# A change to a kernel

A Trainium2 kernel in Tile. Each change is traced through the code before it is run; then its result is given, and at the end why.

## The inputs

From the reference program:

~~~python
D_MODEL = 1024
BATCH = 1
SEQ = 256
DEPTH = 1
N_MIXERS = 3
N_MEM = 256
MIX_WIDTH = (3 * D_MODEL) // 4
XATTN_HEADS = 4
XATTN_WIDTH = D_MODEL - MIX_WIDTH
XATTN_HEAD_DIM = XATTN_WIDTH // XATTN_HEADS
CAT_WIDTH = MIX_WIDTH + XATTN_WIDTH
S5_GROUP = 16
S5_GROUPS = MIX_WIDTH // S5_GROUP
S5_STATE = 64
S5_DT_MIN = 1e-3
S5_DT_MAX = 1e-1
S5_IN = MIX_WIDTH
ML_HEADS = 4
ML_QK = MIX_WIDTH // 2
ML_DQK = ML_QK // ML_HEADS
ML_DV = MIX_WIDTH // ML_HEADS
ML_CONV = 4
ML_CHUNK = 64
ML_IN = 2 * ML_QK + 2 * MIX_WIDTH + 2 * ML_HEADS
RET_HEADS = 4
RET_QK = MIX_WIDTH // 2
RET_DQK = RET_QK // RET_HEADS
RET_DV = MIX_WIDTH // RET_HEADS
RET_CHUNK = 128
RET_IN = 2 * RET_QK + 2 * MIX_WIDTH
ROPE_BASE = 10000.0
N_EXPERTS = 32
TOP_K = 4
D_EXPERT = D_MODEL
SWIGLU_LIMIT = 7.0
SWIGLU_ALPHA = 1.702
MOE_BLOCK = 256
DEEPNORM_ALPHA = (2.0 * DEPTH) ** 0.25
DEEPNORM_BETA = (8.0 * DEPTH) ** -0.25
LN_EPS = 1e-5
kernel_name = 'hybrid_s5_mlstm_retention_moe_deepnorm'
~~~

The reference program's inputs, by name, type and shape:

~~~text
x: float32 [1, 256, 1024]
mem: float32 [1, 256, 1024]
positions: int32 [1, 256]
mem_w_k: float32 [1024, 256]
mem_w_v: float32 [1024, 256]
l0_w_in: float32 [1024, 1024]
l0_s5_a_re: float32 [48, 64]
l0_s5_a_im: float32 [48, 64]
l0_s5_log_dt: float32 [48]
l0_s5_b_re: float32 [48, 64, 16]
l0_s5_b_im: float32 [48, 64, 16]
l0_s5_c_re: float32 [48, 16, 64]
l0_s5_c_im: float32 [48, 16, 64]
l0_s5_d: float32 [768]
l0_s5_w_glu: float32 [768, 768]
l0_s5_b_glu: float32 [768]
l1_w_in: float32 [1024, 2568]
l1_ml_conv_q: float32 [4, 384]
l1_ml_conv_k: float32 [4, 384]
l1_ml_b_i: float32 [4]
l1_ml_b_f: float32 [4]
l1_ml_norm_g: float32 [768]
l2_w_in: float32 [1024, 2560]
l2_ret_norm_g: float32 [768]
l3_w_in: float32 [1024, 1024]
l3_s5_a_re: float32 [48, 64]
l3_s5_a_im: float32 [48, 64]
l3_s5_log_dt: float32 [48]
l3_s5_b_re: float32 [48, 64, 16]
l3_s5_b_im: float32 [48, 64, 16]
l3_s5_c_re: float32 [48, 16, 64]
l3_s5_c_im: float32 [48, 16, 64]
l3_s5_d: float32 [768]
l3_s5_w_glu: float32 [768, 768]
l3_s5_b_glu: float32 [768]
w_out: float32 [1, 1024, 1024]
ln1_g: float32 [1, 1024]
ln1_b: float32 [1, 1024]
ln2_g: float32 [1, 1024]
ln2_b: float32 [1, 1024]
router_w: float32 [1, 1024, 32]
router_b: float32 [1, 32]
exp_w_gu: float32 [1, 32, 1024, 2048]
exp_b_gu: float32 [1, 32, 2048]
exp_w_down: float32 [1, 32, 1024, 1024]
exp_b_down: float32 [1, 32, 1024]
~~~

## The kernel

This version passes the check below. Parts that the changes do not touch are left out, as marked.

~~~python
import math
from contextlib import ExitStack
import concourse.bass as bass
import concourse.tile as tile
from concourse import mybir
from concourse.masks import make_identity
from concourse._compat import with_exitstack
F32 = mybir.dt.float32
I32 = mybir.dt.int32
U32 = mybir.dt.uint32
AF = mybir.ActivationFunctionType
ALU = mybir.AluOpType
AX = mybir.AxisListType
P = 128
D = 1024
NT = 256
KT = D // P
MIX = 768
NG, NS, NH = 48, 64, 16
Q, NC = 8, 32
NE = 32
CAP = 64
ALPHA = 2.0 ** 0.25
LN_EPS = 1e-5
MISS = 8192.0
NBIG = 22
# ... lines 27 to 32 left out
RND = 12582912.0
# ... lines 34 to 64 left out
    dbg=lambda name, ap: None,
):
    nc = tc.nc
    V, S, PE, G, SP = nc.vector, nc.scalar, nc.tensor, nc.gpsimd, nc.sync
    keep = ctx.enter_context(tc.tile_pool(name="keep", bufs=1))
    big = ctx.enter_context(tc.tile_pool(name="big", bufs=NBIG))
    psum = ctx.enter_context(tc.tile_pool(name="psum", bufs=8, space=bass.MemoryType.PSUM))
    dram = ctx.enter_context(tc.tile_pool(name="dram", bufs=1, space=bass.MemoryType.DRAM))
    pre = ExitStack()
    prep = pre.enter_context(tc.tile_pool(name="pre", bufs=1))
    def big_tile(name):
        return big.tile([P, 2048], F32, tag="big", name=name)
    def bank(name):
        return psum.tile([P, 512], F32, tag="ps", name=name)
    def small(name, shape=(P, NG), dt=F32):
        return prep.tile(list(shape), dt, tag=name, name=name)
    def keep_t(name, shape, dt=F32):
        return keep.tile(list(shape), dt, tag=name, name=name)
    last_of = {}
    def pin(ins):
        key = (ins.ins.engine, id(nc.cur_bb.bb))
        if key in last_of:
            tc.add_manual_dep(
                ins.ins, last_of[key],
                mybir.DependencyInfo(mybir.DependencyClass.NoSync, mybir.DependencyReason.DATA), reason="order",
            )
        last_of[key] = ins.ins.name
        return ins
    class Ordered:
        def __init__(self, eng):
            self.eng = eng
        def __getattr__(self, name):
            f = getattr(self.eng, name)
            return f if name == "dma_start" else lambda *a, **k: pin(f(*a, **k))
    S = Ordered(S)
    V = Ordered(V)
    def mm(o, lhsT, rhs, start, stop, shared=False):
        pin(PE.matmul(o, lhsT, rhs, start=start, stop=stop, skip_group_check=shared))
    def tr(o, in_, idn=None):
        pin(PE.transpose(o, in_, ident if idn is None else idn))
    def tt(o, x0, x1, op, eng=None):
        return (eng or V).tensor_tensor(out=o, in0=x0, in1=x1, op=op)
    def ts(o, x0, s1, op0, s2=None, op1=ALU.bypass, eng=None):
        return (eng or V).tensor_scalar(out=o, in0=x0, scalar1=s1, scalar2=s2, op0=op0, op1=op1)
    def stt(o, x0, s, x1, op0, op1):
        return V.scalar_tensor_tensor(out=o, in0=x0, scalar=s, in1=x1, op0=op0, op1=op1)
    ones = keep_t("ones", (P, P))
    V.memset(ones, 1.0)
    ident = keep_t("ident", (P, P))
    make_identity(nc, ident)
    def busy(n):
        ps = bank("busy") if n else None
        for _ in range(n):
            mm(ps[:, 0:P], ones, ones, True, True)
# ... lines 119 to 128 left out
    x_sb = big_tile("x_sb").rearrange("p (i d) -> p i d", i=2)
# ... lines 130 to 164 left out
    for hf, eng in ((0, V.tensor_copy), (1, S.copy)):
# ... lines 166 to 184 left out
    dbg("@xT", None)
    def transposed(name, src):
        t = big_tile(name).rearrange("p (k n) -> p k n", k=KT)
        for i in range(2):
            for k4 in range(2):
                ps = bank(f"{name}{i}{k4}")
                for k in range(4):
                    kt = 4 * k4 + k
                    tr(ps[:, P * k : P * k + P], src[:, i, kt * P : (kt + 1) * P])
                S.copy(t[:, 4 * k4 : 4 * k4 + 4, i * P : (i + 1) * P], ps.rearrange("p (k n) -> p k n", k=4))
        return t
# ... lines 196 to 214 left out
    def together(*chains):
        chains = list(chains)
        while chains:
            chains = [c for c in chains if next(c, chains) is not chains]
    dt, mag, tmp = small("dt"), small("mag"), small("tmp")
    den, num, co_re, co_im = small("den"), small("num"), small("co_re"), small("co_im")
    def denominator():
        yield tt(den, lam_re, lam_re, ALU.mult)
        yield tt(tmp, lam_im, lam_im, ALU.mult)
        yield tt(den, den, tmp, ALU.add)
        yield V.reciprocal(den, den)
    together(dve_exp(dt, par[:, 2, :], "ea"), denominator())
    ang, kf, r1, r2, sgn = small("ang"), small("kf"), small("r1"), small("r2"), small("sgn")
    sn, cs, kh, dl = small("sn"), small("cs"), small("kh"), small("dl")
    def series(o, coef, last):
        yield ts(o, r2, coef[-1], ALU.mult)
        for ck in coef[-2:0:-1]:
            yield stt(o, o, ck, r2, ALU.add, ALU.mult)
        yield stt(o, o, coef[0], last, ALU.add, ALU.mult)
# ... lines 234 to 244 left out
        for _ in range(6):
# ... lines 246 to 252 left out
    def sign():
        for _ in range(3):
            yield
        yield ts(kh, kf, 0.5, ALU.mult, RND, ALU.add)
        yield ts(kh, kh, RND, ALU.subtract, -2.0, ALU.mult)
        yield tt(kh, kh, kf, ALU.add)
        yield tt(kh, kh, kh, ALU.mult)
        yield ts(sgn, kh, -2.0, ALU.mult, 1.0, ALU.add)
    def magnitude():
        yield tt(dl, dt, lam_re, ALU.mult)
        yield from dve_exp(mag, dl, "eb")
    together(angle(), sign(), magnitude())
    def cmul(o_re, o_im, x_re, x_im, y_re, y_im, t1, t2):
        tt(t1, x_re, y_re, ALU.mult)
        tt(t2, x_im, y_im, ALU.mult)
        tt(o_re, t1, t2, ALU.subtract)
        tt(t1, x_re, y_im, ALU.mult)
        tt(t2, x_im, y_re, ALU.mult)
        tt(o_im, t1, t2, ALU.add)
# ... lines 272 to 286 left out
    for n in (1, 2, 4):
        top = [apw[:, k, n : n + 1, :].to_broadcast([P, n, NG]) for k in range(2)]
        cmul(
            apw[:, 0, n + 1 : 2 * n + 1, :], apw[:, 1, n + 1 : 2 * n + 1, :],
            apw[:, 0, 1 : n + 1, :], apw[:, 1, 1 : n + 1, :], top[0], top[1], t1[:, 0:n, :], t2[:, 0:n, :],
        )
    tab = [bank("tab0")[:, 0 : (Q + 1) * NG], bank("tab1")[:, 0 : (Q + 1) * NG]]
    S.copy(tab[0], apw[:, 0].rearrange("p k g -> p (k g)"))
    S.mul(tab[1], apw[:, 1].rearrange("p k g -> p (k g)"), sga)
    tab = [t.rearrange("p (k g) -> p g k", g=NG) for t in tab]
    ca, cb = mats(
        "cab", lambda h: rawc[:, h].rearrange("g q p -> g (q p)"),
        lambda o, v: S.mul(o, v, sgc), lambda o, v, pq: S.mul(o, v, sgc[pq]),
    )
    ca_pad = pad[1]
    G.memset(ca_pad[:, 768:784], 0.0)
    bbt = big_tile("bbt")
    bba, bbb = (bbt[:, 768 * k : 768 * k + 768].rearrange("p (g h) -> p g h", h=NH) for k in range(2))
    tt(bba, ba, co_re.unsqueeze(2).to_broadcast([P, NG, NH]), ALU.mult)
    tt(ba, bb_, co_im.unsqueeze(2).to_broadcast([P, NG, NH]), ALU.mult)
    tt(bba, bba, ba, ALU.add)
    for q in range(2):
        S.copy(bbb[64 * q : 64 * q + 64], bba[64 - 64 * q : P - 64 * q])
    dbg("apw", apw)
    dbg("@M1A", None)
    ptmp = [big_tile(f"ptmp{k}") for k in range(2)]
    def power(name, j, k0, m):
        gs = slice(16 * j, 16 * j + 16)
        o = big_tile(name)
        for dst, mat, tb in ((o, m[0], tab[0]), (ptmp[j % 2], m[1], tab[1])):
            tt(
                dst.rearrange("p (g k h) -> p g k h", g=16, k=Q),
                mat[:, gs, :].unsqueeze(2).to_broadcast([P, 16, Q, NH]),
                tb[:, gs, k0 : k0 + Q].unsqueeze(3).to_broadcast([P, 16, Q, NH]), ALU.mult,
            )
        tt(o, o, ptmp[j % 2], ALU.add, G)
        return [o[:, P * g : P * g + P] for g in range(16)]
    m1p = sum((power(f"m1p{j}", j, 0, (bba, bbb)) for j in range(3)), [])
    dbg("@LD", None)
# ... lines 326 to 331 left out
    for kt in range(KT):
        for q in range(6):
            mm(
                ups[q // 2][:, NT * (q % 2) : NT * (q % 2) + NT], win[kt][:, P * q : P * q + P], xT[:, kt, :],
                kt == 0 and q % 2 == 0, kt == KT - 1, True,
            )
    ut = big_tile("ut")[:, 0:1536].rearrange("p (q s c) -> p q s c", q=6, s=Q)
    for b in range(3):
        S.copy(
            ut[:, 2 * b : 2 * b + 2].rearrange("p q s c -> p q c s"),
            ups[b].rearrange("p (q c s) -> p q c s", q=2, s=Q),
        )
    ud = dram.tile([MIX, NT], F32, tag="ud", name="ud")
# ... lines 345 to 354 left out
    def proj(name, o, lhs_of, rhs_of):
        ps = bank(name)
        for q in range(2):
            for kt in range(KT):
                mm(ps[:, NT * q : NT * q + NT], lhs_of(q, kt), rhs_of(q, kt), kt == 0, kt == KT - 1)
        S.copy(o, ps.rearrange("p (q n) -> p q n", q=2))
    proj("qps", xqT, lambda q, kt: win[kt][:, MIX + P * q : MIX + P * q + P], lambda q, kt: xT[:, kt, :])
    dbg("@M1B", None)
    m1t = []
    for j in range(3):
        t = big_tile(f"m1t{j}")
        for g4 in range(4):
            ps = bank(f"m1tp{j}{g4}")
            for n in range(4):
                tr(ps[:, P * n : P * n + P], m1p[16 * j + 4 * g4 + n])
            S.copy(t[:, 512 * g4 : 512 * g4 + 512], ps)
        m1t += [t[:, P * g : P * g + P] for g in range(16)]
    dbg("@W", None)
# ... lines 373 to 376 left out
    for a in range(2):
        pa = slice(64 * a, 64 * a + 64)
        for o, src in ((cv[pa, 0], cs), (cv[pa, 1], sn), (mv_[pa], mag)):
            G.tensor_copy(o, src[pa].rearrange("p (r a) -> p a r", a=2)[:, a])
    e_, f_ = small("e_", (P, 2, 24)), small("f_", (P, 2, 24))
    r8 = small("r8", (P, 24, NC))
# ... lines 383 to 388 left out
    def cmul4(o_re, o_im, x_re, x_im, y_re, y_im, t):
        yield tt(t[0], x_re, y_re, ALU.mult)
        yield tt(t[1], x_im, y_im, ALU.mult)
        yield tt(t[2], x_re, y_im, ALU.mult)
        yield tt(t[3], x_im, y_re, ALU.mult)
        yield tt(o_re, t[0], t[1], ALU.subtract)
        yield tt(o_im, t[2], t[3], ALU.add)
    def sq(o, i_):
        return cmul4(o[:, 0], o[:, 1], i_[:, 0], i_[:, 1], i_[:, 0], i_[:, 1], s4)
    for o, i_ in ((e_, cv), (f_, e_), (e_, f_)):
        together(sq(o, i_))
# ... lines 400 to 402 left out
    while n < NC:
        b_ = [cur[:, q].unsqueeze(2).to_broadcast([P, 24, n]) for q in range(2)]
        together(
            cmul4(
                wre[:, :, n : 2 * n], wim[:, :, n : 2 * n], wre[:, :, 0:n], wim[:, :, 0:n], b_[0], b_[1],
                [u[:, :, 0:n] for u in us],
            ),
            sq(nxt, cur) if 2 * n < NC else iter(()),
        )
        n, cur, nxt = 2 * n, nxt, cur
    for _ in range(3):
        tt(mv_, mv_, mv_, ALU.mult)
    G.tensor_copy(r8, mv_.unsqueeze(2).to_broadcast([P, 24, NC]))
    G.memset(r8[:, :, 0], 0.0)
    dbg("@K", None)
# ... lines 418 to 421 left out
    for b in range(3):
        ps = bank(f"kb{b}")
        for l in range(4):
            for j in range(4):
                g = 12 * j + 4 * b + l
                mm(
                    ps[32 * j : 32 * j + 32, P * l : P * l + P], ca_pad[:, NH * g : NH * g + 2 * NH], m1p[g],
                    l == 0, True, True,
                )
        S.copy(kr[:, b, :], ps)
    for b in range(3):
        ps = bank(f"kc{b}")
        for l in range(4):
            tr(ps[:, P * l : P * l + P], kr[:, b, P * l : P * l + P])
        S.copy(
            k_sb.rearrange("p (j l) h -> p l j h", j=4)[:, 4 * b : 4 * b + 4],
            ps.rearrange("p (l j h) -> p l j h", l=4, j=4)[:, :, :, 0:NH],
# ... lines 439 to 441 left out
    kd = dram.tile([48, row], F32, tag="kd", name="kd")
    SP.dma_start(kd[:, 0 : 7 * 256].rearrange("r (k n) -> r k n", k=7), zt.unsqueeze(1).to_broadcast([48, 7, 256]))
    tj = []
    for j in range(3):
# ... lines 446 to 453 left out
        SP.dma_start(t, bass.AP(tensor=kj.tensor, offset=kj.offset, ap=[[256, Q], [row, NH], [1, 2048]]))
# ... lines 455 to 458 left out
    dbg("@KM", None)
    proj("kps", kT, lambda q, kt: wk[:, kt, P * q : P * q + P], lambda q, kt: memT[:, kt, :])
    wr = keep_t("wr", (P, KT, NE))
    SP.dma_start(wr, router_w[0].rearrange("(k p) n -> p k n", p=P))
    bgu = keep_t("bgu", (2 * NE, D))
    for b in range(2):
        SP.dma_start(bgu[NE * b : NE * b + NE, :], b_gu[0, :, D * b : D * b + D])
    dbg("@SM", None)
    scores = []
    for i in range(2):
        sc = [bank(f"sc{i}{e}") for e in range(2)]
        for h2 in range(2):
            for e in range(2):
                pe = slice(64 * e, 64 * e + 64)
                mm(
                    sc[e][:, NT * h2 : NT * h2 + NT], xqT[pe, h2, i * P : (i + 1) * P], kT[pe, h2, :],
                    True, True, True,
                )
        scores.append(sc)
    dbg("@SIN", None)
    s_in = big_tile("s_in")[:, 0:1536].rearrange("p (l n) -> p l n", l=6)
    for r2 in range(3):
        ps = bank(f"sip{r2}")
        for rr in range(2):
            for a in range(2):
                for j in range(4):
                    gl = 2 * (2 * r2 + rr) + a
                    mm(
                        ps[32 * j : 32 * j + 32, 256 * rr : 256 * rr + 256]
                        .rearrange("p (q a s) -> p a q s", q=2, a=2)[:, a],
                        u_sb[:, 12 * j + gl, :], m1t[12 * j + gl].rearrange("p (q s) -> p q s", q=2),
                        rr == 0 and a == 0, True, True,
                    )
        S.copy(s_in[:, 2 * r2 : 2 * r2 + 2, :], ps.rearrange("p (l n) -> p l n", l=2))
    svt = big_tile("sv")
    sv = [svt[:, 768 * q : 768 * q + 768] for q in range(2)]
    for q in range(2):
        dst = sv[q].rearrange("p (j l c) -> p l j c", j=4, l=6)
        for l0, l1 in ((0, 4), (4, 6)):
            ps = bank(f"stp{q}{l0}")
            for n in range(l1 - l0):
                tr(ps[:, P * n : P * n + P], s_in[:, l0 + n, P * q : P * q + P])
            S.copy(dst[:, l0:l1], ps[:, 0 : P * (l1 - l0)].rearrange("p (l j c) -> p l j c", j=4, c=NC))
    dbg("@M2A", None)
    m2 = sum((power(f"m2{j}", j, 1, (ca, cb)) for j in range(3)), [])
    dbg("@SMb", None)
    prob = big_tile("prob").rearrange("p (i h m) -> p i h m", i=2, h=4)
    for i, sc in enumerate(scores):
        mx, sm = small(f"mx{i}", (P, 4)), small(f"sm{i}", (P, 4))
        for e in range(2):
# ... lines 509 to 513 left out
        for hd in range(4):
            S.activation(
                prob[:, i, hd, :], sc[hd % 2][:, NT * (hd // 2) : NT * (hd // 2) + NT], AF.Exp,
                bias=mx[:, hd : hd + 1], scale=0.125, accum_out=sm[:, hd : hd + 1],
            )
        V.reciprocal(sm, sm)
# ... lines 520 to 527 left out
    r8f = r8.rearrange("p r c -> p (r c)")
    for o, x0, x1, op in ((g_re, s_re, s_im, ALU.add), (g_im, s_im, s_re, ALU.subtract)):
        tt(ta, x0, w_re, ALU.mult)
        tt(tb, x1, w_im, ALU.mult)
        tt(ta, ta, tb, op)
        V.tensor_tensor_scan(out=o, data0=r8f, data1=ta, initial=0.0, op0=ALU.mult, op1=ALU.add)
# ... lines 534 to 536 left out
    def load_wo(k2):
        t = big_tile(f"wo{k2}").rearrange("p (k n) -> p k n", k=2)
        if k2 == 3:
            SP.dma_start(t, w_out[0, MIX:D, :].rearrange("(k p) n -> p k n", p=P))
        elif k2 < 2:
            SP.dma_start(t, ov[0:P, 2 * k2 : 2 * k2 + 2, :])
        else:
            op = ov[P:192].rearrange("r (q e) n -> e r q n", e=2)
            for e in range(2):
                SP.dma_start(t[64 * e : 64 * e + 64], op[e])
        return [t[:, 0, :], t[:, 1, :]]
    wo += load_wo(3)
    dbg("@SC2", None)
# ... lines 550 to 552 left out
    def most(t):
        return t.rearrange("p (r c) -> p r c", c=NC)[:, :, 0 : NC - 1]
    for q, y0, y1, op in ((0, w_re, w_im, ALU.subtract), (1, w_im, w_re, ALU.add)):
        tt(most(ta), most(g_re), most(y0), ALU.mult)
        tt(most(tb), most(g_im), most(y1), ALU.mult)
        for a in range(2):
            pa = slice(64 * a, 64 * a + 64)
            tt(xv[64 * q : 64 * q + 64, a, :, 1:NC], most(ta)[pa], most(tb)[pa], op)
    dbg("@VM", None)
    proj("vmp", vm, lambda q, kt: memT[:, kt, P * q : P * q + P], lambda q, kt: wv[:, kt, :])
    dbg("@LGL", None)
    wgl = []
    gv = w_glu.rearrange("(j r) n -> r j n", r=192)
    for k2 in range(3):
        t = big_tile(f"wgl{k2}")[:, 0:1536].rearrange("p (k n) -> p k n", k=2)
        if k2 < 2:
            SP.dma_start(t, gv[0:P, 2 * k2 : 2 * k2 + 2, :])
        else:
            gp = gv[P:192].rearrange("r (q e) n -> e r q n", e=2)
            for e in range(2):
# ... lines 573 to 577 left out
    for i in range(2):
        for m in range(2):
            ps = bank(f"pTp{i}{m}")
            for hd in range(4):
                tr(ps[:, P * hd : P * hd + P], prob[:, i, hd, m * P : (m + 1) * P])
            S.copy(pT[:, m, :, i * P : (i + 1) * P], ps.rearrange("p (h n) -> p h n", h=4))
    pv = bank("pv")
    for h2 in range(2):
        for m in range(2):
            for e in range(2):
                hd = 2 * h2 + e
                mm(
                    pv[64 * e : 64 * e + 64, NT * h2 : NT * h2 + NT], vm[:, m, 64 * hd : 64 * hd + 64],
                    pT[:, m, hd, :], m == 0 and h2 == 0, m == 1, True,
                )
    S.copy(ymem, pv.rearrange("p (q n) -> p q n", q=2))
    for k2 in range(3):
        wo += load_wo(k2)
# ... lines 596 to 598 left out
    def out_mem(i):
        for hf in range(2):
            for q in range(2):
                mm(yp[i][hf], cat[q][:, i * P : (i + 1) * P], wo[q][:, 512 * hf : 512 * hf + 512], q == 0, False)
    out_mem(1)
    dbg("@Yt", None)
    yb = [bank(f"yb{b}") for b in range(3)]
    def y_out(gl, j):
        return yb[gl // 4][32 * j : 32 * j + 32, P * (gl % 4) : P * (gl % 4) + P]
    for gl in range(12):
        for j in range(4):
            mm(
                y_out(gl, j).rearrange("p (t h) -> p t h", h=NH), u_sb[:, 12 * j + gl, :], tj[12 * j + gl],
                gl % 4 == 0, False, True,
            )
    dbg("@Yx", None)
    for gl in range(12):
        for j in range(4):
            mm(
                y_out(gl, j), xs[:, 12 * j + gl, :], m2[12 * j + gl],
                False, True, True,
            )
    dbg("@GEL", None)
# ... lines 622 to 633 left out
    for t4 in range(2):
        ts_ = slice(4 * t4, 4 * t4 + 4)
        ps = bank(f"yTa{t4}")
        for t in range(4):
            tr(ps[:, P * t : P * t + P], yg[:, 4 * t4 + t, 0:8, :].rearrange("p g h -> p (g h)"))
        (S.copy if t4 else V.tensor_copy)(yT_v[:, ts_, 0:4, :], ps.rearrange("p (t q c) -> p t q c", t=4, q=4))
    for t4 in range(2):
        ts_ = slice(4 * t4, 4 * t4 + 4)
        ps = bank(f"yTb{t4}")
        for t in range(4):
            tr(ps[0:64, P * t : P * t + P], yg[:, 4 * t4 + t, 8:12, :].rearrange("p g h -> p (g h)"))
        for e, eng in ((0, V.tensor_copy), (1, S.copy)):
            eng(
                yT_v[64 * e : 64 * e + 64, ts_, 4:6, :],
                ps[0:64, :].rearrange("p (t q e c) -> p e t q c", t=4, q=2, e=2)[:, e],
            )
    bgp = bank("bgp")
    tr(bgp[:, 0:6], bg6, ident[0:6, 0:6])
    bglu = small("bglu", (P, 6))
    V.tensor_copy(bglu, bgp[:, 0:6])
    tr(bgp[:, 8:24], gl16, ident[0:16, 0:16])
    gcol, wg, rb2 = small("gcol", (P, 16)), keep_t("wg", (P, KT, NE)), keep_t("rb2", (1, NE))
    V.tensor_copy(gcol, bgp[:, 8:24])
    tt(wg, wr, gcol[:, 0:KT].unsqueeze(2).to_broadcast([P, KT, NE]), ALU.mult, G)
    rbp = bank("rbp")
    for kt in range(KT):
        mm(rbp[0:1, 0:NE], gcol[:, KT + kt : KT + kt + 1], wr[:, kt, :], kt == 0, False)
    mm(rbp[0:1, 0:NE], ones[0:1, 0:1], rb, False, True)
    V.tensor_copy(rb2, rbp[0:1, 0:NE])
    ymT = big_tile("ymT")[:, 0:1536].rearrange("p (q n) -> p q n", q=6)
    for mq in range(6):
        ps = bank(f"zp{mq}")
        for kq in range(6):
            if mq < 4:
                mm(ps[:, 0:NT], wgl[kq][:, 192 * mq : 192 * mq + P], yT[:, kq, :], kq == 0, kq == 5)
                continue
            for e in range(2):
                c0 = 192 * (2 * (mq - 4) + e) + P
                mm(ps[64 * e : 64 * e + 64, 0:NT], wgl[kq][:, c0 : c0 + 64], yT[:, kq, :], kq == 0, kq == 5, True)
        S.activation(sgm[:, mq % 2, :], ps[:, 0:NT], AF.Sigmoid, bias=bglu[:, mq : mq + 1], scale=1.0)
        tt(ymT[:, mq, :], yT[:, mq, :], sgm[:, mq % 2, :], ALU.mult)
    dbg("ymT", ymT)
    dbg("@OUT", None)
    x_sb = big_tile("x2").rearrange("p (i d) -> p i d", i=2)
    for i in (1, 0):
        SP.dma_start(x_sb[:, i, :], x[0, i * P : (i + 1) * P, :])
    gb = big_tile("gb").rearrange("p (r n) -> p r n", r=2)
    def spread(o, src):
        for r in range(2):
            for hf in range(2):
                ps = bank(f"{o.name}{r}{hf}")
                mm(ps, ident[0:2, r : r + 1].to_broadcast([2, P]), src[:, 512 * hf : 512 * hf + 512], True, True)
                S.copy(o[:, r, 512 * hf : 512 * hf + 512], ps)
    for r, src in enumerate((ln1_g, ln1_b)):
        SP.dma_start(gb[:, r, :], src.rearrange("o n -> (o n)").partition_broadcast(P))
    def norm_stats(pre_, hf, n):
        st = keep_t(f"st{n}", (P, 2, 6)) if hf == 0 else norm_of[n]
        norm_of[n] = st
        V.bn_stats(st[:, hf, :], pre_[:, 512 * hf : 512 * hf + 512])
    norm_of = {}
    def norm_of_stats(n):
        mv = keep_t(f"mv{n}", (P, 2))
        ve, yv, tv_ = (keep_t(f"{k}{n}", (P, 1)) for k in ("ve", "yv", "tv"))
        sh = keep_t(f"sh{n}", (P, 1), I32)
        V.bn_aggr(mv, norm_of[n])
        ts(ve, mv[:, 1:2], LN_EPS, ALU.add)
        ts(sh, ve.bitcast(I32), 1, ALU.arith_shift_right)
        ts(yv.bitcast(I32), sh, -1.0, ALU.mult, float(0x5F3759DF), ALU.add)
        f = 1.0
        for _ in range(3):
            stt(tv_, yv, ve, yv, ALU.mult, ALU.mult)
            stt(yv, tv_, 3.0 * f * f, yv, ALU.subtract, ALU.mult)
            f = -2.0 * f**3
        ts(yv, yv, 1.0 / f, ALU.mult)
        return mv[:, 0:1], yv
    iota_i, iota_j = small("iota_i", (P, CAP), I32), small("iota_j", (P, NE), I32)
    iota64 = keep_t("iota64", (P, CAP))
    G.iota(iota_i, pattern=[[1, CAP]], base=-int(MISS), channel_multiplier=0)
    G.tensor_copy(iota64, iota_i)
    iota32 = keep_t("iota32", (P, NE))
    G.iota(iota_j, pattern=[[1, NE]], base=0, channel_multiplier=0)
    G.tensor_copy(iota32, iota_j)
    lower = keep_t("lower", (P, P))
    G.affine_select(
        out=lower, in_=ones, compare_op=ALU.is_gt, fill=0.0, base=0, pattern=[[1, P]], channel_multiplier=-1
    )
    h_sb = big_tile("h_sb").rearrange("p (i d) -> p i d", i=2)
    def affine(i, hf, eng):
        hs = slice(512 * hf, 512 * hf + 512)
        tt(h_sb[:, i, hs], x_sb[:, i, hs], gb[:, 0, hs], ALU.mult, eng)
        tt(h_sb[:, i, hs], h_sb[:, i, hs], gb[:, 1, hs], ALU.add, eng)
    cat += [ymT[:, q, :] for q in range(6)]
    for i in range(2):
        for hf in range(2):
            hs = slice(512 * hf, 512 * hf + 512)
            for q in range(2, 8):
                mm(yp[i][hf], cat[q][:, i * P : (i + 1) * P], wo[q][:, hs], False, q == 7)
            stt(x_sb[:, i, hs], x_sb[:, i, hs], ALPHA, yp[i][hf], ALU.mult, ALU.add)
            norm_stats(x_sb[:, i, :], hf, f"a{i}")
        mean, rs = norm_of_stats(f"a{i}")
        for hf in range(2):
            hs = slice(512 * hf, 512 * hf + 512)
            ts(x_sb[:, i, hs], x_sb[:, i, hs], mean, ALU.subtract, rs, ALU.mult)
        affine(i, 0, G)
        if i == 0:
            affine(i, 1, G)
    bdt = big_tile("bd")
    bd = bdt[0:NE, 0:D]
    SP.dma_start(bd, b_down[0])
    dbg("@router", None)
    hT = big_tile("hT").rearrange("p (k n) -> p k n", k=KT)
    lg, m8, ix = keep_t("lg", (P, 2, NE)), keep_t("m8", (P, 2, 8)), keep_t("ix", (P, 2, 8), U32)
    ixf, ex, sm2 = keep_t("ixf", (P, 2, 4)), keep_t("ex", (P, 2, 4)), keep_t("sm2", (P, 2))
    oh4, og4 = (bdt[:, D + NT * k : D + NT * k + NT].rearrange("p (i k e) -> p i k e", i=2, e=NE) for k in (1, 2))
    msk, gate, rk = (keep_t(n, (P, 2, NE)) for n in ("msk", "gate", "rk"))
    def logits(i):
        for k4 in range(2):
            ps = bank(f"hTp{i}{k4}")
            for k in range(4):
                kt = 4 * k4 + k
                tr(ps[:, P * k : P * k + P], x_sb[:, i, kt * P : (kt + 1) * P])
            S.copy(hT[:, 4 * k4 : 4 * k4 + 4, i * P : (i + 1) * P], ps.rearrange("p (k n) -> p k n", k=4))
        ps = bank(f"lgp{i}")
        mm(ps[0:NE, 0:P], rb2, ones[0:1, :], True, False)
        for kt in range(KT):
            mm(ps[0:NE, 0:P], wg[:, kt, :], hT[:, kt, i * P : (i + 1) * P], False, kt == KT - 1)
        lgt = bdt[0:NE, D + 768 + P * i : D + 768 + P * i + P]
        S.copy(lgt, ps[0:NE, 0:P])
        return lgt
    def logits_t(i, lgt):
        ps = bank(f"lgq{i}")
        tr(ps[:, 0:NE], lgt, ident[0:NE, 0:NE])
        return ps[:, 0:NE]
    def chosen(i, lgp):
        V.tensor_copy(lg[:, i, :], lgp)
        V.max(out=m8[:, i, :], in_=lg[:, i, :])
        V.max_index(out=ix[:, i, :], in_max=m8[:, i, :], in_values=lg[:, i, :])
        V.tensor_copy(ixf[:, i, :], ix[:, i, 0:4])
        tt(
            oh4[:, i], iota32.unsqueeze(1).to_broadcast([P, 4, NE]), ixf[:, i].unsqueeze(2).to_broadcast([P, 4, NE]),
            ALU.is_equal,
        )
        V.tensor_reduce(out=msk[:, i, :], in_=oh4[:, i].rearrange("p k e -> p e k"), axis=AX.X, op=ALU.add)
    def ranks(i, ps):
        stt(rk[:, i, :], msk[:, i, :], -MISS, ps, ALU.mult, ALU.add)
    def up_bias(n, sel):
        ps = [bank(f"gu{b}_{n}") for b in range(2)]
        for hf in range(2):
            for b in range(2):
                mm(
                    ps[b][64 * hf : 64 * hf + 64, :], sel[b],
                    bgu[NE * b : NE * b + NE, 512 * hf : 512 * hf + 512], True, False, True,
                )
        return ps
    def sel_of(e):
        return [ident[NE * b : NE * b + NE, NE * b + e : NE * b + e + 1].to_broadcast([NE, CAP]) for b in range(2)]
    lg0 = logits(0)
    ps = up_bias("e0", sel_of(0))
# ... lines 792 to 795 left out
    rkp0, rkp1 = bank("rkp0"), bank("rkp1")
    mm(rkp0[:, 0:NE], lower, msk[:, 0, :], True, True)
    ranks(0, rkp0[:, 0:NE])
    busy(2)
    lg1 = logits_t(1, lg1)
    mm(rkp1[:, 0:NE], ones, msk[:, 0, :], True, False, True)
    dbg("@experts", None)
    acc = big_tile("acc").rearrange("p (i d) -> p i d", i=2)
    def acc_init():
        ps = bank("gTp")
        for i in range(2):
            tr(ps[0:NE, P * i : P * i + P], gate[:, i, :])
        gT = bdt[0:NE, D : D + 2 * P].rearrange("p (i t) -> p i t", i=2)
        S.copy(gT, ps[0:NE, 0:NT].rearrange("p (i n) -> p i n", i=2))
        for i in range(2):
            for hf in range(2):
                ps = bank(f"aip{i}{hf}")
                mm(ps, gT[:, i, :], bd[:, 512 * hf : 512 * hf + 512], True, True)
                V.scalar_tensor_tensor(
                    out=acc[:, i, 512 * hf : 512 * hf + 512], in0=h_sb[:, i, 512 * hf : 512 * hf + 512],
                    scalar=ALPHA, in1=ps, op0=ALU.mult, op1=ALU.add,
                )
    pre.close()
    work = ctx.enter_context(tc.tile_pool(name="work", bufs=2))
    def wt(shape, tag, name, dt=F32):
        n = 2 if tag in ("ogT", "y") else 1
        return work.tile(list(shape), dt, tag=tag, name=f"{tag}_{name}", bufs=n)
    def gather(n, rank, base, between=lambda: None):
        oh = wt((P, 2, CAP), "oh", n)
        ps = bank(f"xgp_{n}")
        for i in range(2):
            if i:
                between()
            ts(oh[:, i, :], base, rank[i], ALU.is_equal)
            for kt in range(KT):
                mm(
                    ps[:, CAP * kt : CAP * kt + CAP], h_sb[:, i, kt * P : (kt + 1) * P], oh[:, i, :],
                    kt == 0 and i == 0, i == 1, True,
                )
        xg = wt((P, KT, CAP), "xg", n)
        S.copy(xg, ps.rearrange("p (k c) -> p k c", k=KT))
        return xg
    def slot_gates(og, rank, gt, base):
        for i in range(2):
            ts(og[:, i, :], base, rank[i], ALU.is_equal, gt[i], ALU.mult)
    def gates_t(n, og, k):
        ps = bank(f"ogp_{n}")
        for i in range(2):
            tr(ps[0:k, P * i : P * i + P], og[:, i, 0:k])
        ogT = wt((P, 2, P), "ogT", n)
        S.copy(ogT[0:k], ps[0:k, 0:NT].rearrange("p (i t) -> p i t", i=2))
        return ogT
    def up(ps, xg, w_of):
        for kt in range(KT):
            w = w_of(kt)
            for b in range(2):
                for hf in range(2):
                    mm(
                        ps[b][64 * hf : 64 * hf + 64, :], xg[:, kt, :],
                        w[:, D * b + 512 * hf : D * b + 512 * hf + 512], False, kt == KT - 1, True,
                    )
    def act(n, ps):
        xl_, xr = wt((P, 512), "xl", n), wt((P, 512), "xr", n)
        sg = wt((P, 512), "sg", n)
        V.tensor_scalar(out=xl_, in0=ps[0], scalar1=7.0, scalar2=None, op0=ALU.min)
        S.activation(sg, xl_, AF.Sigmoid, scale=1.702)
        V.tensor_scalar(out=xr, in0=ps[1], scalar1=7.0, scalar2=-7.0, op0=ALU.min, op1=ALU.max)
        V.scalar_tensor_tensor(out=xr, in0=xr, scalar=1.0, in1=xl_, op0=ALU.add, op1=ALU.mult)
        V.tensor_tensor(out=xr, in0=xr, in1=sg, op=ALU.mult)
        return xr
    def act_t(n, a):
        ps = bank(f"atp_{n}")
        for c in range(4):
            tr(ps[:, P * c : P * c + P], a[:, P * c : P * c + P])
        at = wt((P, 512), "xl", f"t{n}")
        S.copy(at, ps)
        at = at.rearrange("p (c s) -> p c s", c=4)
        return at
    def down(n, at, w_of, y):
        ps = bank(f"dn_{n}")
        for kk in range(KT):
            w = w_of(kk)
            for dh in range(2):
                mm(
                    ps[64 * dh : 64 * dh + 64, :], at[:, kk % 4, 64 * (kk // 4) : 64 * (kk // 4) + 64],
                    w[:, 512 * dh : 512 * dh + 512], kk == 0, kk == KT - 1, True,
                )
        for dh, eng in ((0, V.tensor_copy), (1, S.copy)):
            eng(y[:, 512 * dh : 512 * dh + 512], ps[64 * dh : 64 * dh + 64, :])
    def combine(n, y, ogT, done=lambda i, dh: None):
        for i in range(2):
            for dh in range(2):
                ps = bank(f"cb{i}{dh}_{n}")
                ds_ = slice(512 * dh, 512 * dh + 512)
                mm(ps, ogT[:, i, :], y[:, ds_], True, True)
                last_of["acc"] = tt(acc[:, i, ds_], acc[:, i, ds_], ps, ALU.add).ins.name
                done(i, dh)
    def load_gu(n, src, kt):
        t = big_tile(f"gu{kt}_{n}")
        SP.dma_start(t, src[kt * P : (kt + 1) * P, :])
        return t
    def load_down(n, src, k2):
        t = big_tile(f"dn{k2}_{n}").rearrange("p (k n) -> p k n", k=2)
        SP.dma_start(t, src[2 * k2 * P : (2 * k2 + 2) * P, :].rearrange("(k p) n -> p k n", p=P))
        return [t[:, 0, :], t[:, 1, :]]
    def gather_of(e, *between):
        return gather(f"e{e}", [rk[:, i, e : e + 1] for i in range(2)], iota64, *between)
    def slot_gates_of(e):
        slot_gates(
            og[:, :, CAP * (e % 2) : CAP * (e % 2) + CAP], [rk[:, i, e : e + 1] for i in range(2)],
            [gate[:, i, e : e + 1] for i in range(2)], iota64,
        )
    def rest_of_ranks():
        chosen(1, lg1)
        busy(0)
        mm(rkp1[:, 0:NE], lower, msk[:, 1, :], False, True, True)
        ranks(1, rkp1[:, 0:NE])
        busy(3)
    xg = gather_of(0, rest_of_ranks)
    V = nc.vector
    for i in range(2):
        tt(ex[:, i, :], m8[:, i, 0:4], m8[:, i, 0:1].to_broadcast([P, 4]), ALU.subtract)
        S.activation(ex[:, i, :], ex[:, i, :], AF.Exp, accum_out=sm2[:, i : i + 1])
    V.reciprocal(sm2, sm2)
    tt(ex, ex, sm2.unsqueeze(2).to_broadcast([P, 2, 4]), ALU.mult)
    tt(og4, oh4, ex.unsqueeze(3).to_broadcast([P, 2, 4, NE]), ALU.mult)
    for i in range(2):
        V.tensor_reduce(out=gate[:, i, :], in_=og4[:, i].rearrange("p k e -> p e k"), axis=AX.X, op=ALU.add)
    og = wt((P, 2, 2 * CAP), "og", "e0")
    slot_gates_of(0)
    cnt_f = keep_t("cnt_f", (1, 1))
    dbg("rk", rk)
    dbg("gate", gate)
    y = last = None
    for e in range(NE):
        gu = [load_gu(f"e{e}", w_gu[0, e], kt) for kt in range(KT)]
        dn = []
        for k2 in range(4):
            dn += load_down(f"e{e}", w_down[0, e], k2)
        if e == NE - 1:
            cnt = wt((1, 1), "cnt", "cnt", I32)
            tc.add_manual_dep(
                V.tensor_copy(cnt, cnt_f).ins, last_of["acc"],
                mybir.DependencyInfo(mybir.DependencyClass.NoSync, mybir.DependencyReason.DATA), reason="order",
            )
            fullest = nc.values_load(cnt, min_val=0, max_val=NT)
        up(ps, xg, lambda kt: gu[kt])
        if e == 0:
            for i in range(2):
                mm(rkp0[0:1, NE : 2 * NE], ones[:, 0:1], msk[:, i, :], i == 0, i == 1, True)
            V.tensor_reduce(out=cnt_f, in_=rkp0[0:1, NE : 2 * NE], axis=AX.X, op=ALU.max)
            acc_init()
        a = act(f"e{e}", ps)
        if e % 2 == 0:
            y = wt((P, D), "y", f"e{e}")
        if last is not None:
            combine(*last)
            last = None
        if e + 1 < NE:
            if e % 2:
                ogT = gates_t(f"e{e}", og, P)
                og = wt((P, 2, 2 * CAP), "og", f"e{e + 1}")
            xg = gather_of(e + 1)
            slot_gates_of(e + 1)
        elif e % 2:
            ogT = gates_t(f"e{e}", og, P)
        at = act_t(f"e{e}", a)
        if e + 1 < NE:
            ps = up_bias(f"e{e + 1}", sel_of(e + 1))
        down(f"e{e}", at, lambda kk: dn[kk], y[64 * (e % 2) : 64 * (e % 2) + 64, :])
        if e % 2:
            last = (f"e{e}", y, ogT)
    combine(*last)
    with tc.If(fullest > CAP):
        ecur, pidx = keep_t("ecur", (P, 1)), keep_t("pidx", (P, 1))
        pidx_i, tidx = keep_t("pidx_i", (P, 1), I32), keep_t("tidx", (P, 1), I32)
        G.iota(pidx_i, pattern=[[0, 1]], base=0, channel_multiplier=1)
        V.tensor_scalar(out=tidx, in0=pidx_i, scalar1=31, scalar2=None, op0=ALU.bitwise_and)
        V.tensor_copy(pidx, tidx)
        V.memset(ecur, 0.0)
        with tc.For_i(0, NE, 1) as e:
            eoh, esel = wt((P, NE), "eoh", "f"), wt((P, 1), "esel", "f")
            V.tensor_scalar(out=eoh, in0=iota32, scalar1=ecur, scalar2=None, op0=ALU.is_equal)
            V.tensor_tensor(out=esel, in0=pidx, in1=ecur, op=ALU.is_equal)
            er, eg, et = wt((P, 2), "er", "f"), wt((P, 2), "eg", "f"), wt((P, 2, NE), "et", "f")
            eb = eoh.unsqueeze(1).to_broadcast([P, 2, NE])
            V.tensor_tensor(out=et, in0=rk, in1=eb, op=ALU.mult)
            V.tensor_reduce(out=er, in_=et, axis=AX.X, op=ALU.add)
            V.tensor_tensor(out=et, in0=gate, in1=eb, op=ALU.mult)
            V.tensor_reduce(out=eg, in_=et, axis=AX.X, op=ALU.add)
            sel = [esel[NE * b : NE * b + NE, :].to_broadcast([NE, CAP]) for b in range(2)]
            for rnd in range(1, NT // CAP):
                base = wt((P, CAP), "base", f"b{rnd}")
                ts(base, iota64, float(CAP * rnd), ALU.add)
                og = wt((P, 2, 2 * CAP), "og", f"f{rnd}")
                erank = [er[:, i : i + 1] for i in range(2)]
                xg = gather(f"f{rnd}", erank, base)
                slot_gates(og[:, :, 0:CAP], erank, [eg[:, i : i + 1] for i in range(2)], base)
                ogT = gates_t(f"f{rnd}", og, CAP)
                gsrc = w_gu[0, bass.ds(e, 1)].rearrange("o k n -> (o k) n")
                dsrc = w_down[0, bass.ds(e, 1)].rearrange("o k n -> (o k) n")
                ps = up_bias(f"f{rnd}", sel)
                up(ps, xg, lambda kt: load_gu(f"f{rnd}", gsrc, kt))
                a = act(f"f{rnd}", ps)
                dn = []
                for k2 in range(4):
                    dn += load_down(f"f{rnd}", dsrc, k2)
                y = wt((P, D), "y", f"f{rnd}")
                down(f"f{rnd}", act_t(f"f{rnd}", a), lambda kk: dn[kk], y[0:CAP, :])
                combine(f"f{rnd}", y[0:CAP, :], ogT[0:CAP])
            V.tensor_scalar(out=ecur, in0=ecur, scalar1=1.0, scalar2=None, op0=ALU.add)
    dbg("@ln2", None)
    rows2 = big_tile("rows2")[0:2, 0:D]
    for r, src in enumerate((ln2_g, ln2_b)):
        SP.dma_start(rows2[r : r + 1, :], src)
    gb2 = big_tile("gb2").rearrange("p (r n) -> p r n", r=2)
    spread(gb2, rows2)
    for i in range(2):
        o = big_tile(f"o{i}")[:, 0:D]
        for hf in range(2):
            norm_stats(acc[:, i, :], hf, f"b{i}")
        mean, rs = norm_of_stats(f"b{i}")
        for hf in range(2):
            hs = slice(512 * hf, 512 * hf + 512)
            stt(acc[:, i, hs], acc[:, i, hs], mean, gb2[:, 0, hs], ALU.subtract, ALU.mult)
            stt(o[:, hs], acc[:, i, hs], rs, gb2[:, 1, hs], ALU.mult, ALU.add)
            (SP if hf else S).dma_start(out[0, i * P : (i + 1) * P, hs], o[:, hs])
_INS = [
    'x', 'mem', 'mem_w_k', 'mem_w_v', 'l0_w_in', 'l0_s5_a_re', 'l0_s5_a_im', 'l0_s5_log_dt', 'l0_s5_b_re',
    'l0_s5_b_im', 'l0_s5_c_re', 'l0_s5_c_im', 'l0_s5_d', 'l0_s5_w_glu', 'l0_s5_b_glu', 'w_out', 'ln1_g', 'ln1_b',
    'ln2_g', 'ln2_b', 'router_w', 'router_b', 'exp_w_gu', 'exp_b_gu', 'exp_w_down', 'exp_b_down',
]
_OUTS = [((1, 256, 1024), 'float32')]
def kernel(**inputs):
    import numpy as _np
    import concourse.bacc as _bacc
    import concourse.tile as _tile
    from concourse import mybir as _mybir
    from concourse.bass_utils import run_bass_kernel_spmd as _run
    nc = _bacc.Bacc("TRN2", target_bir_lowering=False, num_devices=1)
    arrays, args = {}, []
    for name in _INS:
        a = _np.ascontiguousarray(inputs[name])
        arrays[f"in_{name}_dram"] = a
        args.append(nc.dram_tensor(f"in_{name}_dram", a.shape, _mybir.dt.from_np(a.dtype), kind="ExternalInput").ap())
    for i, (shape, dtype) in enumerate(_OUTS):
        dt = _mybir.dt.from_np(_np.dtype(dtype))
        args.append(nc.dram_tensor(f"out_{i}_dram", shape, dt, kind="ExternalOutput").ap())
    with _tile.TileContext(nc) as tc:
        kernel_body(tc, *args)
    r = _run(nc, [arrays], core_ids=[0])
    got = tuple(r.results[0][f"out_{i}_dram"] for i in range(len(_OUTS)))
    return got[0]
~~~

## The check

Each version is built for the chip and then run in the instruction-level simulator with its race detector on. The run must end, and the outputs must be finite and agree with the reference within bounds. A version can fail by a data race, a semaphore race, a deadlock, NaN or inf, wrong values, a read of memory that it has not written, or a refusal by the build. The simulator fills memory that was never written with NaN and refuses most reads of bytes that still belong to an earlier tile. Tile gives a tile its slot at its first write; tiles of one tag take their slots in the order in which the code first writes them, while other ready work may be reordered; a deadlock over slots is found when the kernel is built.

## Change 1, to the kernel above

~~~diff
--- before.py
+++ after.py
@@ -678,18 +678,12 @@
     for i in (1, 0):
         SP.dma_start(x_sb[:, i, :], x[0, i * P : (i + 1) * P, :])
     gb = big_tile("gb").rearrange("p (r n) -> p r n", r=2)
-    def spread(o, src):
-        for r in range(2):
-            for hf in range(2):
-                ps = bank(f"{o.name}{r}{hf}")
-                mm(ps, ident[0:2, r : r + 1].to_broadcast([2, P]), src[:, 512 * hf : 512 * hf + 512], True, True)
-                S.copy(o[:, r, 512 * hf : 512 * hf + 512], ps)
     for r, src in enumerate((ln1_g, ln1_b)):
         SP.dma_start(gb[:, r, :], src.rearrange("o n -> (o n)").partition_broadcast(P))
-    def norm_stats(pre_, hf, n):
+    def norm_stats(half, hf, n):
         st = keep_t(f"st{n}", (P, 2, 6)) if hf == 0 else norm_of[n]
         norm_of[n] = st
-        V.bn_stats(st[:, hf, :], pre_[:, 512 * hf : 512 * hf + 512])
+        V.bn_stats(st[:, hf, :], half)
     norm_of = {}
     def norm_of_stats(n):
         mv = keep_t(f"mv{n}", (P, 2))
@@ -729,8 +723,8 @@
             for q in range(2, 8):
                 mm(yp[i][hf], cat[q][:, i * P : (i + 1) * P], wo[q][:, hs], False, q == 7)
             stt(x_sb[:, i, hs], x_sb[:, i, hs], ALPHA, yp[i][hf], ALU.mult, ALU.add)
-            norm_stats(x_sb[:, i, :], hf, f"a{i}")
-        mean, rs = norm_of_stats(f"a{i}")
+            norm_stats(x_sb[:, i, hs], hf, f"{i}")
+        mean, rs = norm_of_stats(f"{i}")
         for hf in range(2):
             hs = slice(512 * hf, 512 * hf + 512)
             ts(x_sb[:, i, hs], x_sb[:, i, hs], mean, ALU.subtract, rs, ALU.mult)
@@ -907,7 +901,6 @@
         )
     def rest_of_ranks():
         chosen(1, lg1)
-        busy(0)
         mm(rkp1[:, 0:NE], lower, msk[:, 1, :], False, True, True)
         ranks(1, rkp1[:, 0:NE])
         busy(3)
@@ -926,8 +919,35 @@
     cnt_f = keep_t("cnt_f", (1, 1))
     dbg("rk", rk)
     dbg("gate", gate)
+    def finish(n, src, early):
+        o = big_tile(f"o_{n}").rearrange("p (i d) -> p i d", i=2)
+        for i in range(2):
+            for hf in range(2):
+                early(i, hf)
+                norm_stats(src[i][hf], hf, f"{i}")
+            mean, rs = norm_of_stats(f"{i}")
+            nb = keep_t(f"nb{i}", (P, 1))
+            stt(nb, mean, -1.0, rs, ALU.mult, ALU.mult)
+            for hf in (1, 0):
+                hs = slice(512 * hf, 512 * hf + 512)
+                oh = o[:, i, hs]
+                if hf:
+                    S.activation(oh, src[i][hf], AF.Identity, bias=nb, scale=rs)
+                    tt(oh, oh, gb2[:, 0, hs], ALU.mult, G)
+                    tt(oh, oh, gb2[:, 1, hs], ALU.add, V if i else G)
+                else:
+                    stt(oh, src[i][hf], mean, gb2[:, 0, hs], ALU.subtract, ALU.mult)
+                    stt(oh, oh, rs, gb2[:, 1, hs], ALU.mult, ALU.add)
+            for hf in range(2):
+                hs = slice(512 * hf, 512 * hf + 512)
+                (SP if hf else S).dma_start(out[0, i * P : (i + 1) * P, hs], o[:, i, hs])
     y = last = None
     for e in range(NE):
+        if e == NE - 2:
+            rows2 = big_tile("rows2")[0:2, 0:D]
+            for r, src in enumerate((ln2_g, ln2_b)):
+                SP.dma_start(rows2[r : r + 1, :], src)
+            gb2 = big_tile("gb2").rearrange("p (r n) -> p r n", r=2)
         gu = [load_gu(f"e{e}", w_gu[0, e], kt) for kt in range(KT)]
         dn = []
         for k2 in range(4):
@@ -945,6 +965,18 @@
                 mm(rkp0[0:1, NE : 2 * NE], ones[:, 0:1], msk[:, i, :], i == 0, i == 1, True)
             V.tensor_reduce(out=cnt_f, in_=rkp0[0:1, NE : 2 * NE], axis=AX.X, op=ALU.max)
             acc_init()
+        if e == NE - 2:
+            for r in range(2):
+                for hf in range(2):
+                    hs = slice(512 * hf, 512 * hf + 512)
+                    bc = bank(f"bc{r}{hf}")
+                    mm(bc, ident[0:2, r : r + 1].to_broadcast([2, P]), rows2[:, hs], True, True)
+                    S.copy(gb2[:, r, hs], bc)
+        if e == NE - 1:
+            accp = [[bank(f"accp{i}{hf}") for hf in range(2)] for i in range(2)]
+            for i in range(2):
+                for hf in range(2):
+                    mm(accp[i][hf], ident, acc[:, i, 512 * hf : 512 * hf + 512], True, False)
         a = act(f"e{e}", ps)
         if e % 2 == 0:
             y = wt((P, D), "y", f"e{e}")
@@ -965,8 +997,15 @@
         down(f"e{e}", at, lambda kk: dn[kk], y[64 * (e % 2) : 64 * (e % 2) + 64, :])
         if e % 2:
             last = (f"e{e}", y, ogT)
-    combine(*last)
+    _, y, ogT = last
+    finish(
+        "e", accp,
+        lambda i, hf: mm(accp[i][hf], ogT[:, i, :], y[:, 512 * hf : 512 * hf + 512], False, True),
+    )
     with tc.If(fullest > CAP):
+        for i in range(2):
+            for hf in range(2):
+                V.tensor_copy(acc[:, i, 512 * hf : 512 * hf + 512], accp[i][hf])
         ecur, pidx = keep_t("ecur", (P, 1)), keep_t("pidx", (P, 1))
         pidx_i, tidx = keep_t("pidx_i", (P, 1), I32), keep_t("tidx", (P, 1), I32)
         G.iota(pidx_i, pattern=[[0, 1]], base=0, channel_multiplier=1)
@@ -1004,22 +1043,9 @@
                 down(f"f{rnd}", act_t(f"f{rnd}", a), lambda kk: dn[kk], y[0:CAP, :])
                 combine(f"f{rnd}", y[0:CAP, :], ogT[0:CAP])
             V.tensor_scalar(out=ecur, in0=ecur, scalar1=1.0, scalar2=None, op0=ALU.add)
-    dbg("@ln2", None)
-    rows2 = big_tile("rows2")[0:2, 0:D]
-    for r, src in enumerate((ln2_g, ln2_b)):
-        SP.dma_start(rows2[r : r + 1, :], src)
-    gb2 = big_tile("gb2").rearrange("p (r n) -> p r n", r=2)
-    spread(gb2, rows2)
-    for i in range(2):
-        o = big_tile(f"o{i}")[:, 0:D]
-        for hf in range(2):
-            norm_stats(acc[:, i, :], hf, f"b{i}")
-        mean, rs = norm_of_stats(f"b{i}")
-        for hf in range(2):
-            hs = slice(512 * hf, 512 * hf + 512)
-            stt(acc[:, i, hs], acc[:, i, hs], mean, gb2[:, 0, hs], ALU.subtract, ALU.mult)
-            stt(o[:, hs], acc[:, i, hs], rs, gb2[:, 1, hs], ALU.mult, ALU.add)
-            (SP if hf else S).dma_start(out[0, i * P : (i + 1) * P, hs], o[:, hs])
+        finish(
+            "f", [[acc[:, i, 512 * hf : 512 * hf + 512] for hf in range(2)] for i in range(2)], lambda i, hf: None
+        )
 _INS = [
     'x', 'mem', 'mem_w_k', 'mem_w_v', 'l0_w_in', 'l0_s5_a_re', 'l0_s5_a_im', 'l0_s5_log_dt', 'l0_s5_b_re',
     'l0_s5_b_im', 'l0_s5_c_re', 'l0_s5_c_im', 'l0_s5_d', 'l0_s5_w_glu', 'l0_s5_b_glu', 'w_out', 'ln1_g', 'ln1_b',
~~~

### Trace

1. Hunks in order.
- `spread` is deleted. `norm_stats` now takes the half directly.
- The LN1 call passes `x_sb[:, i, hs]` and the names become `"0"`/`"1"`, giving `keep` tags `st0`, `mv0` and so on.
- `busy(0)` is deleted.
- `finish` is added: `big` tile `o_{n}`, `keep` tags `nb0`/`nb1`, and stores to `out`.
- At `e == NE - 2`, `rows2` and `gb2` (tag `big`) are created, and four `bc` banks fill `gb2` after `up`.
- At `e == NE - 1`, four `accp` banks receive `acc` through `ident`.
- The last `combine` is replaced by `finish("e", accp, ...)`.
- Inside the `If`, `acc` is reloaded from `accp`, and `finish("f", ...)` ends the block. The old tail is gone.

2. `norm_stats` and deletions. The old slice was `pre_[:, 512*hf : 512*hf+512]`. The new argument is `x_sb[:, i, hs]` with the same `hs`, so the bytes are equal. The only printed use of `spread` was the removed tail. `busy(0)` gives `ps = None` and an empty loop, so nothing was issued. Lines 792 to 795 are unseen.

3. Does the shared tag `st0` clash? `keep` has one slot per tag. LN1's `st0`, `mv0`, `ve0`, `yv0`, `tv0`, `sh0` are last read by the LN1 `ts(x_sb...)` or before it. The `finish("e")` tiles come long after and need only that release. `finish("f")` needs the "e" readers: the stt, the activation and `nb`. All of these precede the `If`. No later code reads an old `mean` or `rs`. Space shrinks, since the `b0`/`b1` set disappears and only two [P,1] tags are added.

4. Does `accp` hold the right sum? `last` is set at odd `e` and combined at the following even one.
- At e=1, `last` is set; at e=2, `combine`.
- At e=29, `last` is set; at e=30, `combine(*last)` and `last = None`.
- At e=31, `last` is None until the end of the trip.
So when `mm(accp[i][hf], ident, acc[...], True, False)` is issued at e=31, `acc` already has every pair through 28/29, and the matmul has a read-after-write dependency on the e=30 adds. The pair 30/31 enters by `mm(accp[i][hf], ogT[:, i, :], y[...], False, True)`, the same operands that `combine` used. Nothing is counted twice or lost.

5. Accumulation bits. Each `accp` group owns a full [128, 512] fp32 bank. The first matmul has start on all 128 partitions and sets the bits of all 512 columns. Between it and the closing matmul, PE writes `ogp`, `atp` and `dn`, which are other live tiles in other banks. The Trainium skill's PSUM page limits a clear to the output's own bank and quadrants, so the open groups survive. Only one group is open per bank.

6. PSUM slots, eight of them. At e=30 after `up`, `gu0`/`gu1` are held, and the four `bc` banks are each freed by their `S.copy`. These copies stand before the sigmoid in the pinned S order, and their inputs are the `bc` matmuls, which need only `rows2` and `ident`. Then come four `cb`, `xgp`, `atp`, two `gu` and `dn`, each evacuated. At e=31, two `gu` plus four `accp` make six. `act` frees the `gu` pair after `up`, while `ogp` and `atp` can use the other two. `dn` needs one more, which the copies to `ogT` or `at` release. The S order is sigmoid, ogT copy, at copy, down copy, and each input comes from earlier PE work. No cycle.

7. Inside the `If`, could `accp` keep its banks until the block ends? Four banks would remain. A round uses `xgp` (freed), `ogp` (freed), two `gu`, `atp`, `dn`, then `cb` banks one at a time. At most two `gu` and one or two others are needed together. Four are enough even on that reading.

8. `big` slots, 22. Around e=30, `h_sb`, `acc`, `rows2` and twelve weight tiles make 15, and `gb2` makes 16. `gb2` is first written after the e=30 loads and before the e=31 loads. Its write waits on `up` of e=30, whose weights already own slots. The e=31 loads may start later, which costs only time. After that, `h_sb`, `acc`, `gb2`, twelve weights and `o_e` make 16. The loop body streams twelve tiles beside `h_sb`, `acc`, `gb2` and perhaps `o_e`. It fits.

9. `gb2` contents. `rows2[r : r + 1, :]` is written for r=0,1. `ident[0:2, r:r+1]` broadcast to [2,128] selects row r. Four copies cover r=0,1 and both halves, a total of 2048 columns. The first reader is `finish`. No byte is unwritten.

10. `finish` operands. `bn_stats` reads 512 fp32 from one bank. `stt(nb, mean, -1.0, rs, ...)` gives −mean·rs, with both streams in SBUF. The activation gives x·rs − mean·rs, using ScalarE's pointer scale and bias. GpSimd then touches only `oh` and `gb2`, both SBUF. The hf=0 stt has one PSUM stream. Its result (x−mean)·g·rs+b equals the hf=1 form. `rs` is a tile passed as `scale`, whereas the printed calls pass immediates or a possible tile (`S.mul(..., sga)`). Tiles and views share attributes here, since the old code used `o.name` on a rearranged view, so no refusal is visible. `V` is `nc.vector` by this point.

11. Bank collisions. S reads `accp[i][1]` while V reads `accp[i][0]`: different banks. V's `bn_stats` on `[i][1]` precedes S through `mean` and `rs`. PE closing `accp[1][*]` uses other banks than `accp[0][*]`. The `If` copy on V reads `accp[i][1]` after S; Tile serializes two engines within a tensor's bank.

12. Double store to `out`. `finish("e")` stores, and in the overflow branch `finish("f")` stores the same rows. Issue order would not order DMA completion. Safety there rests on the write-after-write dependency tracked for the same `out` region. The Trainium skill does not say how the builder treats kernel outputs. The branch requires `fullest > 64`, while the mean load is 256·4/32 = 32, so it is probably not even entered. A residual risk, not a finding.

13. Python scope. `_, y, ogT = last` rebinds before the lambda, and the lambda is called within `finish`, before the `If` reassigns `y`. `ps` is not overwritten by the `bc` block, so `act` still sees the `gu` banks. The `If` copies the full `accp` into `acc` before overflow combines add to it, so the values agree.

14. Weighing. No certain fault emerges. The riskiest new access is the long-lived `accp` accumulation read straight from PSUM by V and S. It is closed by `False, True` in the `early` matmul on a private bank. The second-riskiest is the rewrite of `out` in the conditional block. The forecast is a pass.

Verdict before the run: it passes the check (chance of passing: 84 in 100).

### Result

The version deadlocked.

~~~text
DeadlockException: Deadlock detected!
Tile gu0_f1_5733 (needed by I-5672, BassTileLoopBlock from kernel.py::1015) is waiting for a slot of tag 'big' of pool 'big' (bufs=22); only 3 of that tag's slots are held (by acc_1386, gb2_5333, h_sb_1225), but this control-flow block can't start until as many are free as its body uses.
If the tiles on a line above must be live at the same time, raise bufs= for their tag or give some of them another tag.
  line 1070, in kernel: with _tile.TileContext(nc) as tc:
~~~

## Trying a fix

The message names the block at line 1015 of the changed file, which by the hunk numbers is `with tc.For_i(0, NE, 1) as e:`. It cannot start because fewer `big` slots are free than its body uses. With 22 slots and `acc`, `gb2` and `h_sb` holding 3, 19 are free. The body names 12 weight tiles in each of 3 unrolled rounds, 36 in all, so likely it was planned with the 20 slots left beside `h_sb` and `acc`, which it reads itself. The passing version had only those two outside. The change makes `gb2` before the loop, and `finish("f", ...)` reads it after, so it spans a loop that never uses it. Step 8 counted twelve streamed tiles. The repair must end `gb2` at `finish("e", ...)`. A fresh tile filled after the loop does that without taking more SBUF.

~~~diff
--- before.py
+++ after.py
@@ -1044,4 +1044,7 @@
                 combine(f"f{rnd}", y[0:CAP, :], ogT[0:CAP])
             V.tensor_scalar(out=ecur, in0=ecur, scalar1=1.0, scalar2=None, op0=ALU.add)
+        gb2 = big_tile("gb2_f").rearrange("p (r n) -> p r n", r=2)
+        for r, src in enumerate((ln2_g, ln2_b)):
+            SP.dma_start(gb2[:, r, :], src.rearrange("o n -> (o n)").partition_broadcast(P))
         finish(
             "f", [[acc[:, i, 512 * hf : 512 * hf + 512] for hf in range(2)] for i in range(2)], lambda i, hf: None
~~~

The first `gb2` now has its last reader before the `If`, leaving `acc` and `h_sb` and 20 free slots, as in the passing version. `gb2_f` follows the loop's tiles in tag order, and the closure `finish` picks up the rebound name. The broadcast load repeats the form used for `ln1_g`. The main risk is a hidden second deadlock over `ps`: the four `accp` banks are read inside the `If` and may stay held across the loop. Chance of passing: 77 in 100.

The patched version deadlocked.

~~~text
DeadlockException: Deadlock detected!
Tile xgp_f1_5699 (needed by I-5672, BassTileLoopBlock from kernel.py::1015) is waiting for a slot of tag 'ps' of pool 'psum' (bufs=8); only 4 of that tag's slots are held (by accp00_5551, accp01_5552, accp10_5553, accp11_5554), but this control-flow block can't start until as many are free as its body uses.
If the tiles on a line above must be live at the same time, raise bufs= for their tag or give some of them another tag.
  line 1073, in kernel: with _tile.TileContext(nc) as tc:
~~~

### A second try, on top of the first

The first fault is gone: the message no longer names `big`, and a second one that it hid now shows, of the same kind. The same block at line 1015, `tc.For_i`, now waits for a slot of `ps` for `xgp_f1`. Of 8 slots, `accp00`, `accp01`, `accp10` and `accp11` hold 4, so 4 are free and the body uses more, likely all 8 in the passing version. The four tiles are made outside the `If`, but `V.tensor_copy(acc[...], accp[i][hf])`, which the change put inside it, reads them there. Though those copies stand before the loop, the banks are still held at its start, likely because a tile made outside is released only after the whole `If`. Step 7 judged four banks enough. The repair has to put the last reader of `accp` before the `If`, so the copies move out.

~~~diff
--- before.py
+++ after.py
@@ -1003,8 +1003,8 @@
         lambda i, hf: mm(accp[i][hf], ogT[:, i, :], y[:, 512 * hf : 512 * hf + 512], False, True),
     )
+    for i in range(2):
+        for hf in range(2):
+            V.tensor_copy(acc[:, i, 512 * hf : 512 * hf + 512], accp[i][hf])
     with tc.If(fullest > CAP):
-        for i in range(2):
-            for hf in range(2):
-                V.tensor_copy(acc[:, i, 512 * hf : 512 * hf + 512], accp[i][hf])
         ecur, pidx = keep_t("ecur", (P, 1)), keep_t("pidx", (P, 1))
         pidx_i, tidx = keep_t("pidx_i", (P, 1), I32), keep_t("tidx", (P, 1), I32)
~~~

All readers of `accp` now stand before the `If`, so its four banks are released and 8 slots are free at the loop, as in the passing version. The copies follow the closing matmuls, and `acc` holds the same sum as before. They now run whatever the branch, and without overflow their result goes unread. What remains is the `gb2_f` and `o_f` pair after the loop, and the two stores to `out`, neither yet seen to run. Chance of passing: 86 in 100.

The patched version passed the check.

The pass bears out that `gb2` and the four `accp` banks stood in the loop's way. It does not confirm the planned figures of 20 and 8 slots, nor show that the overflow branch with `gb2_f` and `o_f` was entered; the patched version was not run on a chip. The patch cures the fault for the check. It gives up the change's conditional copies to `acc`, which now always run.

## Why change 1 failed

A Tile loop is placed as one block: it starts only when each tag has as many free slots as its body uses, less those that tiles it uses, here `h_sb` and `acc`, already hold. A tile made outside and still in use after it keeps its slot throughout. The second run adds that a tile made outside an `If` and read inside it may keep its slot across a loop there, even with the read earlier. Before the change, `gb2` followed the loop and `accp` did not exist.

On a chip. The build stops while the instructions are being ordered, so no program exists and nothing reaches a chip.

The trace in hindsight. Step 8 went wrong: "The loop body streams twelve tiles beside `h_sb`, `acc`, `gb2` and perhaps `o_e`. It fits." Twelve is one round; a body trip has 3 × 12 = 36. Slots do recycle inside the body, since 36 tiles share at most 22 slots. What the step did not ask is how many slots must be free before the block can start. It listed `gb2` as live, but did not compare its lifetime with the old code's.

Step 7 asked the right question, whether `accp` keeps its banks to the end of the `If`, and then sized the loop by the same peak: "Four are enough even on that reading." The first try's run shows that four were too few. Its forecast had named that risk.

Step 12's double store to `out` remains in the patched version, which still calls `finish("f", ...)` after `finish("e", ...)`. Step 14 ranked neither the slots nor the loop among the risks.

To carry over. When a change makes a tile before a Tile loop and leaves a reader after it, or reads it inside the `If` that encloses the loop, count the slots of its tag held across the loop. Compare the rest with the slots that the whole body uses as a block, less those that tiles it uses already hold. That number can exceed the peak of one round. Where it is not known, leaving as many slots free as in the version that built is the safe choice. Do this for each pool, PSUM too.
